# A change to a kernel

A Trainium2 kernel in Tile for eight cores. Each change is traced through the code before it is run; then its result is given, and at the end why.

## The inputs

From the reference program:

~~~python
D_MODEL = 1024
BATCH = 1
SEQ = 2048
DEPTH = 1
N_META = 16
ATT_HEAD_DIM = 128
ATT_HEADS = D_MODEL // ATT_HEAD_DIM
ATT_WIDTH = ATT_HEADS * ATT_HEAD_DIM
LRU_WIDTH = D_MODEL
LRU_BLOCK_DIM = 64
LRU_BLOCKS = LRU_WIDTH // LRU_BLOCK_DIM
MIX_WIDTH = ATT_WIDTH + LRU_WIDTH
IN_WIDTH = 4 * ATT_WIDTH + 2 * LRU_WIDTH
CONV_WIDTH = 4
LRU_C = 8.0
Q_BLOCK = 128
RMS_EPS = 1e-6
kernel_name = "hymba_stickbreak_rglru_hybrid"
_drawn_inputs = setup_float32
def setup_float32(seed: int = 0) -> dict:
    key = jax.random.key(0)
    ks = jax.random.split(key, 16)
    f32 = jnp.float32
    x = jax.random.normal(ks[0], (BATCH, SEQ, D_MODEL), f32)
    meta_tokens = jax.random.normal(ks[1], (N_META, D_MODEL), f32)
    pre_g = 1.0 + 0.02 * jax.random.normal(ks[2], (DEPTH, D_MODEL), f32)
    post_g = 1.0 + 0.02 * jax.random.normal(ks[3], (DEPTH, D_MODEL), f32)
    w_in = jax.random.normal(ks[4], (DEPTH, D_MODEL, IN_WIDTH), f32) * D_MODEL ** -0.5
    w_out = jax.random.normal(ks[5], (DEPTH, MIX_WIDTH, D_MODEL), f32) * MIX_WIDTH ** -0.5
    att_out_g = 1.0 + 0.02 * jax.random.normal(ks[6], (DEPTH, ATT_WIDTH), f32)
    lru_out_g = 1.0 + 0.02 * jax.random.normal(ks[7], (DEPTH, LRU_WIDTH), f32)
    conv_w = jax.random.normal(ks[8], (DEPTH, CONV_WIDTH, LRU_WIDTH), f32) * CONV_WIDTH ** -0.5
    conv_b = 0.1 * jax.random.normal(ks[9], (DEPTH, LRU_WIDTH), f32)
    gate_a_w = jax.random.normal(ks[10], (DEPTH, LRU_BLOCKS, LRU_BLOCK_DIM, LRU_BLOCK_DIM), f32) * LRU_BLOCK_DIM ** -0.5
    gate_a_b = 0.1 * jax.random.normal(ks[11], (DEPTH, LRU_WIDTH), f32)
    gate_x_w = jax.random.normal(ks[12], (DEPTH, LRU_BLOCKS, LRU_BLOCK_DIM, LRU_BLOCK_DIM), f32) * LRU_BLOCK_DIM ** -0.5
    gate_x_b = 0.1 * jax.random.normal(ks[13], (DEPTH, LRU_WIDTH), f32)
    a_c = jax.random.uniform(ks[14], (DEPTH, LRU_WIDTH), f32, 0.9, 0.999)
    a0 = a_c ** (1.0 / LRU_C)
    lru_lambda = jnp.log(a0) - jnp.log1p(-a0)
    return {"x": x, "meta_tokens": meta_tokens, "pre_g": pre_g, "post_g": post_g,
            "w_in": w_in, "w_out": w_out, "att_out_g": att_out_g, "lru_out_g": lru_out_g,
            "conv_w": conv_w, "conv_b": conv_b, "gate_a_w": gate_a_w, "gate_a_b": gate_a_b,
            "gate_x_w": gate_x_w, "gate_x_b": gate_x_b, "lru_lambda": lru_lambda}
def setup_float32(seed=0):
    import zlib
    import numpy as np
    out = dict(_drawn_inputs(seed))
    spreads = {}
    factors = {'pre_g': 2.768,
     'post_g': 4.242,
     'att_out_g': 5.473,
     'lru_out_g': 5.939,
     'gate_a_b': 5.026,
     'gate_x_b': 3.06}
    for name, (base, spread) in spreads.items():
        noise = np.random.default_rng([zlib.crc32(name.encode()), seed]).standard_normal(out[name].shape)
        drawn = base * np.exp(spread * noise) if base else spread * noise
        out[name] = __import__('jax').numpy.asarray(drawn.astype(out[name].dtype))
    for name, factor in factors.items():
        out[name] = (out[name] * factor).astype(out[name].dtype)
    return out
def setup_inputs():
    return {k: jnp.asarray(v).astype(jnp.bfloat16) for k, v in setup_float32(0).items()}
~~~

## The kernel

This version passes the check below.

~~~python
import ml_dtypes
import numpy as np
import concourse.bass as bass
from concourse import mybir
F32 = mybir.dt.float32
BF = mybir.dt.bfloat16
A = mybir.ActivationFunctionType
O = mybir.AluOpType
AX = mybir.AxisListType
ALL = ("core_a", "core_b", "hbm")
G = [list(range(8))]
EPS = 1e-6
NWARM = 12
SCALE = float(1.0 / np.sqrt(128.0).astype(np.float32))
def input_shard_spec():
    return {
        "conv_w": (None, None, ALL),
        "conv_b": (None, ALL),
        "gate_a_b": (None, ALL),
        "gate_x_b": (None, ALL),
        "lru_lambda": (None, ALL),
        "att_out_g": (None, ALL),
        "lru_out_g": (None, ALL),
        "gate_a_w": (None, ALL, None, None),
        "gate_x_w": (None, ALL, None, None),
    }
PIECES = ((0, 4), (4, 2), (6, 1), (7, 1))
QP = tuple(slice(32 * (j % 4), 32 * (j % 4 + n)) for j, n in PIECES)
def piece_of(i):
    j = i // 2
    p = next(p for p, (a, n) in enumerate(PIECES) if j < a + n)
    return p, 4 * (i % 2), 32 * (j - PIECES[p][0])
def kernel(tc, ins, outs):
    nc = tc.nc
    out = outs[0][0]
    x = ins["x"][0]
    with (
        tc.sbuf_pool(name="const", bufs=1) as cp,
        tc.sbuf_pool(name="work", bufs=2) as wp,
        tc.psum_pool(name="ps", bufs=2) as ps,
    ):
        ident_d = nc.inline_tensor(np.eye(128).astype(ml_dtypes.bfloat16), name="ident_d")
        qi = np.arange(128)
        mask_np = np.where(qi[None, :] < qi[:, None], 0.0, -1e30).astype(ml_dtypes.bfloat16)
        mask_d = nc.inline_tensor(mask_np, name="mask_d")
        pid = nc.sync.partition_id()
        xloc = cp.tile([128, 4, 1024], BF, name="xloc", tag="rt")
        ident = cp.tile([128, 128], BF, name="ident")
        for b, n in ((0, 1), (1, 1), (2, 2)):
            nc.scalar.dma_start(
                out=xloc[:, b : b + n], in_=x[128 * b : 128 * (b + n), :].rearrange("(b p) d -> p b d", p=128)
            )
            if b == 0:
                nc.scalar.dma_start(out=ident[:], in_=ident_d[:])
        rows = cp.tile([32, 128], BF, name="rows")
        nc.vector.memset(rows[:], 0.0)
        nc.scalar.dma_start(out=rows[0:8, :], in_=ins["pre_g"][0].rearrange("(a p) -> a p", p=128))
        xres0 = cp.tile([128, 1024], BF, name="xres0")
        xres12 = cp.tile([128, 1024], BF, name="xres12")
        xown = [(xres0 if p == 0 else xres12)[q, :] for p, q in enumerate(QP)]
        def load_own(j):
            t = xres0 if j < 4 else xres12
            nc.sync.dma_start(out=t[32 * (j % 4) : 32 * (j % 4) + 32, :], in_=x[bass.ds(pid * 32 + 256 * j, 32), :])
        prow = cp.tile([32, 128], BF, name="prow")
        nc.vector.memset(prow[:], 0.0)
        nc.gpsimd.dma_start(out=prow[8:12, :], in_=ins["conv_w"][0])
        for j, n in enumerate(["conv_b", "gate_a_b", "gate_x_b", "lru_lambda", "att_out_g", "lru_out_g"]):
            nc.gpsimd.dma_start(out=prow[12 + j : 13 + j, :], in_=ins[n][:, :])
        win = cp.tile([128, 8, 6, 128], BF, name="win")
        wv = ins["w_in"][0].rearrange("(a p) c -> p a c", p=128)
        def load_win(g):
            nc.sync.dma_start(out=win[:, :, g, :], in_=wv[:, :, bass.ds(pid * 128 + g * 1024, 128)])
        xg2 = wp.tile([128, 2048], BF, name="xg2", tag="yl")
        xg = xg2[:, 0:1024]
        nc.sync.dma_start(out=xg, in_=x[bass.ds(pid * 128 + 512, 128), :])
        load_win(0)
        load_win(1)
        xsh2 = wp.tile([128, 2048], BF, name="xsh2", tag="yl")
        xsh, xsh_h = xsh2[:, 0:1024], xsh2[:, 1024:1536]
        nc.sync.dma_start(out=xsh, in_=x[bass.ds((pid // 2) * 128 + 1536, 128), :])
        nc.sync.dma_start(out=xsh_h, in_=x[bass.ds((pid // 2) * 128 + 1536, 128), bass.ds((pid % 2) * 512, 512)])
        xm = wp.tile([16, 1024], BF, name="xm", tag="om", bufs=4)
        nc.sync.dma_start(out=xm[:, 0:1024], in_=ins["meta_tokens"][:, :])
        load_win(2)
        load_win(3)
        load_win(4)
        load_win(5)
        mask = cp.tile([128, 128], BF, name="mask")
        nc.sync.dma_start(out=mask[:], in_=mask_d[:])
        gw = {}
        for n in ("gate_a_w", "gate_x_w"):
            t = cp.tile([128, 128], BF, name=n)
            nc.vector.memset(t[:], 0.0)
            nc.sync.dma_start(out=t[0:64, 0:64], in_=ins[n][0, 0])
            nc.sync.dma_start(out=t[64:128, 64:128], in_=ins[n][0, 1])
            gw[n] = t
        for j in range(8):
            load_own(j)
        pg = cp.tile([128, 1024], BF, name="pg")
        nc.sync.dma_start(out=pg[:], in_=ins["post_g"][0:1, :].broadcast_to([128, 1024]))
        mhalf = cp.tile([128, 1], F32, name="mhalf")
        nc.vector.memset(mhalf[:], -0.5)
        epsv = cp.tile([128, 1], F32, name="epsv")
        nc.vector.memset(epsv[:], EPS)
        ones = cp.tile([128, 1], BF, name="ones")
        nc.vector.memset(ones[:], 1.0)
        u03 = cp.tile([128, 2, 4096], BF, name="u03", tag="u03")
        u0 = u03[:, 0].rearrange("p (a b t) -> p a b t", a=8, b=4)
        ag = [
            cp.tile([128, 8, 8, 128], BF, name="ag0", tag="ag0")[:],
            u03[:, 1].rearrange("p (r a t) -> p r a t", r=8, a=4),
        ]
        uTm = cp.tile([128, 8, 128], BF, name="uTm")
        nc.gpsimd.memset(uTm[:], 0.0)
        def rstd(ssum, q):
            m = wp.tile([128, 1], F32, name="rs_m", tag="rs_m")
            nc.vector.tensor_scalar(out=m[q, :], in0=ssum, scalar1=1.0 / 1024.0, scalar2=EPS, op0=O.mult, op1=O.add)
            r = wp.tile([128, 1], F32, name="rs_r", tag="rs_r", bufs=4)
            nc.gpsimd.tensor_tensor(out=r[q, :], in0=m[q, :], in1=mhalf[q, :], op=O.pow)
            return r
        def norm_sq(src, n, on_act=True):
            sq = wp.tile([n, 1024], BF, name="sq", tag="sq")
            ss = wp.tile([n, 1], F32, name="ss", tag="ss", bufs=4)
            if on_act:
                nc.scalar.activation(sq[:], src, A.Square, accum_out=ss[:])
            else:
                nc.vector.scalar_tensor_tensor(
                    out=sq[:], in0=src, scalar=1.0, in1=src, op0=O.mult, op1=O.mult, accum_out=ss[:]
                )
            return ss
        def norm_root(ss, n):
            r = wp.tile([n, 1], F32, name="nr", tag="nr", bufs=4)
            nc.scalar.activation(r[:], ss[:], A.Sqrt, scale=1.0 / 1024.0, bias=epsv[0:n, :])
            return r
        def norm_x(src, r, n, na=8):
            nc.vector.reciprocal(out=r[:], in_=r[:])
            xs = wp.tile([n, 1024], BF, name="xs", tag="xs")
            nc.vector.tensor_scalar(out=xs[:, 0 : na * 128], in0=src, scalar1=r[:, 0:1], scalar2=None, op0=O.mult)
            pt = ps.tile([128, 8, 128], BF, name="pt", tag="wT")
            for a in range(na):
                nc.tensor.transpose(pt[:, a, 0:n], xs[:, a * 128 : (a + 1) * 128], ident[0:n, 0:n])
            return pt
        def norm_out(pt, dst, n, na=8):
            nc.vector.tensor_copy(out=dst, in_=pt[:, 0:na, 0:n])
        def gather(p, un):
            with tc.collective(replica_groups=G, shared_outs=[ag[p]], sems=1, stream=f"ag{p}") as cc:
                inc = cc.remote_dma_broadcast_einops(
                    ag[p].rearrange("p r a t -> p r (a t)"),
                    un[:].rearrange("p a t -> p (a t)"),
                    remote_sem=cc.sems[0],
                    repeat="R p f -> S p R f",
                )
                cc.wait_inc(cc.sems[0], inc, acquire=[ag[p]])
        preg = cp.tile([128, 8], BF, name="preg")
        def scale_win(g, eng):
            eng.tensor_tensor(
                out=win[:, :, g, :],
                in0=win[:, :, g, :],
                in1=preg[:].unsqueeze(2).broadcast_to([128, 8, 128]),
                op=O.mult,
            )
        prm = cp.tile([128, 32], F32, name="prm")
        conv_b, ga_b, gx_b, lam, att_g, lru_g = (prm[:, 12 + j : 13 + j] for j in range(6))
        cdiag = cp.tile([128, 4, 128], BF, name="cdiag")
        c8 = cp.tile([128, 1], F32, name="c8")
        c8n = cp.tile([128, 1], F32, name="c8n")
        sp = cp.tile([128, 1], F32, name="sp")
        def params():
            prm_ps = ps.tile([128, 32], BF, name="prm_ps", tag="mm")
            nc.tensor.transpose(prm_ps[:], prow[:], ident[0:32, 0:32])
            nc.vector.tensor_copy(out=prm[:], in_=prm_ps[:])
            nc.vector.tensor_scalar(out=sp[:], in0=lam, scalar1=-1.0, scalar2=None, op0=O.mult)
            nc.vector.tensor_tensor(out=sp[:], in0=sp[:], in1=lam, op=O.max)
            nc.scalar.activation(sp[:], sp[:], A.Sigmoid)
            nc.scalar.activation(sp[:], sp[:], A.Ln)
            nc.vector.scalar_tensor_tensor(out=sp[:], in0=lam, scalar=0.0, in1=sp[:], op0=O.min, op1=O.add)
            nc.vector.tensor_scalar(out=c8[:], in0=sp[:], scalar1=-8.0, scalar2=None, op0=O.mult)
            nc.vector.tensor_scalar(out=c8n[:], in0=sp[:], scalar1=8.0, scalar2=None, op0=O.mult)
            for j in range(4):
                nc.vector.tensor_scalar(
                    out=cdiag[:, j], in0=ident[:], scalar1=prm[:, 8 + j : 9 + j], scalar2=None, op0=O.mult
                )
        wout = cp.tile([128, 16, 1024], BF, name="wout")
        wo = ins["w_out"][0].rearrange("(a p) c -> p a c", p=128)
        def load_wout():
            for h in range(2):
                nc.vector.tensor_copy(out=wout[:, 8 * h, 0:2], in_=ag[1][:, 7, 3, 126:128])
                nc.sync.dma_start(out=wout[:, h * 8 : (h + 1) * 8], in_=wo[:, h * 8 : (h + 1) * 8])
        NP = 17 * 128
        kT = cp.tile([128, NP], BF, name="kT")
        qT = cp.tile([128, 2048], BF, name="qT")
        v = cp.tile([128, 17, 128], BF, name="v")
        ga = cp.tile([128, 2048], BF, name="ga")
        gl = cp.tile([128, 2048], BF, name="gl")
        xl = cp.tile([128, 3 + 2064], BF, name="xl")
        nc.vector.memset(xl[:, 0:3], 0.0)
        def u(g, a):
            if g == 0:
                return u0[:, a]
            if g == 3:
                return ag[1][:, a // 4 :: 2, a % 4, :]
            return ag[0][:, 4 * (g - 1) : 4 * g, a, :]
        def ub(g, b, a):
            if g == 0:
                return u0[:, a, b]
            if g == 3:
                return ag[1][:, 2 * b + a // 4, a % 4, :]
            return ag[0][:, 4 * (g - 1) + b, a, :]
        def proj(which, g, use):
            p = ps.tile([128, 512], F32, name="mm", tag="mm")
            for a in range(8):
                nc.tensor.matmul(p[:], lhsT=win[:, a, which, :], rhs=u(g, a), start=a == 0, stop=a == 7)
                if a % 2 == 1 and a < 7:
                    yield
            use(p)
            yield
        def proj_meta(which):
            p = ps.tile([128, 16], F32, name="mm", tag="mm")
            for a in range(8):
                nc.tensor.matmul(p[:], lhsT=win[:, a, which, :], rhs=uTm[:, a, 112:128], start=a == 0, stop=a == 7)
            return p
        def proj_q(g):
            return proj(0, g, lambda p: nc.scalar.copy(qT[:, g * 512 : (g + 1) * 512], p[:]))
        def proj_k(g):
            return proj(1, g, lambda p: nc.scalar.copy(kT[:, 128 + g * 512 : 128 + (g + 1) * 512], p[:]))
        def proj_x(g):
            return proj(4, g, lambda p: nc.scalar.copy(xl[:, 19 + g * 512 : 19 + (g + 1) * 512], p[:]))
        def proj_v(g):
            p = ps.tile([128, 4, 128], F32, name="mm", tag="mm")
            for b in range(4):
                for a in range(8):
                    nc.tensor.matmul(p[:, b], lhsT=ub(g, b, a), rhs=win[:, a, 2, :], start=a == 0, stop=a == 7)
                if b < 3:
                    yield
            nc.vector.tensor_copy(out=v[:, 1 + 4 * g : 5 + 4 * g], in_=p[:])
            yield
        def gate(which, g, dst, gvec):
            def use(p):
                s = wp.tile([128, 512], BF, name="sg", tag="sg")
                nc.scalar.activation(s[:], p[:], A.Sigmoid)
                nc.vector.scalar_tensor_tensor(
                    out=dst[:, g * 512 : (g + 1) * 512], in0=p[:], scalar=gvec, in1=s[:], op0=O.mult, op1=O.mult
                )
            return proj(which, g, use)
        def gate_a(g):
            return gate(3, g, ga, att_g)
        def gate_l(g):
            return gate(5, g, gl, lru_g)
        mA = [cp.tile([128, 8, 16 * n + 1], F32, name=f"mA{p}") for p, (_, n) in enumerate(PIECES)]
        mL = [cp.tile([128, 8, 65], F32, name=f"mL{p}") for p in range(2)]
        for p in range(1, len(PIECES)):
            nc.gpsimd.memset(mA[p][:, :, 16 * PIECES[p][1]], 0.0)
        class Unit:
            def __init__(self, i, hi, first):
                self.i, self.hi, self.first = i, hi, first
                self.c1 = hi // 128
                self.c0 = max(0, self.c1 - 8)
                self.last = self.c0 == 0
        def units_of(i):
            hi, first = 128 * (i + 2), True
            while hi > 0:
                yield Unit(i, hi, first)
                hi, first = hi - 1024, False
        carry = {}
        def stage_z(U):
            i, hi, base = U.i, U.hi, U.c0 * 128
            prev = None if U.first else carry[i]
            w = U.w = wp.tile([128, 1024], BF, name="w", tag="w", bufs=5)
            if U.last:
                nc.gpsimd.memset(w[:, 0:112], 0.0)
            P = wp.tile([128, 1026], F32, name="P", tag="P", bufs=3)
            n1 = hi - base
            if prev is None:
                nc.gpsimd.memset(P[:, n1 : n1 + 1], 1.0)
            else:
                nc.gpsimd.tensor_copy(out=P[:, n1 : n1 + 1], in_=prev)
            for s in range(2):
                lo = max(112, base, hi - 512)
                n, l = hi - lo, lo - base
                if n <= 0:
                    break
                om = wp.tile([128, 520], F32, name="om", tag="om", bufs=4)
                z = ps.tile([128, 512], F32, name="z", tag="z")
                diag = U.first and s == 0
                nc.tensor.matmul(z[:, 0:n], lhsT=qT[:, i * 128 : (i + 1) * 128], rhs=kT[:, lo:hi], start=True, stop=not diag)
                if diag:
                    nc.tensor.matmul(z[:, n - 128 : n], lhsT=ident[:], rhs=mask[:], start=False, stop=True)
                nc.scalar.activation(om[:, 0:n], z[:, 0:n], A.Sigmoid, scale=-SCALE)
                nc.vector.tensor_tensor_scan(
                    out=P[:, l : l + n][:, ::-1],
                    data0=om[:, 0:n][:, ::-1],
                    data1=om[:, 0:n][:, ::-1],
                    initial=1.0 if prev is None else prev,
                    op0=O.mult,
                    op1=O.min,
                )
                nc.gpsimd.tensor_tensor(out=w[:, l : l + n], in0=P[:, l + 1 : l + n + 1], in1=P[:, l : l + n], op=O.subtract)
                prev = P[:, l : l + 1]
                hi = lo
            carry[i] = prev
        def stage_t(U):
            n = U.c1 - U.c0
            pt = ps.tile([128, 8, 128], BF, name="wT_ps", tag="wT")
            for c in range(n):
                nc.tensor.transpose(pt[:, c], U.w[:, c * 128 : (c + 1) * 128], ident[:])
            U.wt = wp.tile([128, 8, 128], BF, name="wt", tag="wt", bufs=3)
            if U.i >= 12 and (U.i < 15 or U.first):
                nc.scalar.copy(U.wt[:, 0:n], pt[:, 0:n])
            else:
                nc.vector.tensor_copy(out=U.wt[:, 0:n], in_=pt[:, 0:n])
        oacc = {}
        def stage_v(U):
            i, n = U.i, U.c1 - U.c0
            if U.first:
                oacc[i] = ps.tile([128, 128], F32, name="o", tag="o")
            o = oacc[i]
            for c in range(n):
                nc.tensor.matmul(
                    o[:], lhsT=v[:, U.c0 + c], rhs=U.wt[:, c], start=U.first and c == 0, stop=U.last and c == n - 1
                )
            if U.last:
                finish(o[:], i)
        pending = []
        def finish(o_ap, i):
            p, s0, t0 = piece_of(i)
            m = mA[p]
            T2 = 16 * PIECES[p][1]
            sq = wp.tile([128, 128], BF, name="osq", tag="osq")
            nc.scalar.activation(sq[:], o_ap, A.Square)
            nc.vector.tensor_tensor(
                out=m[:, s0 : s0 + 4, t0 // 2 : t0 // 2 + 16].bitcast(BF),
                in0=o_ap.rearrange("p (k t) -> p k t", k=4),
                in1=ga[:, i * 128 : (i + 1) * 128].rearrange("p (k t) -> p k t", k=4),
                op=O.mult,
            )
            if i % 2 == 1 and i // 2 in [j for j, _ in PIECES]:
                announce(rA[p], m)
            def sums():
                s = ps.tile([128, 4], F32, name="ss_ps", tag="o")
                q = slice(QP[p].start + t0, QP[p].start + t0 + 32)
                for j in range(4):
                    nc.tensor.matmul(
                        s[q, j : j + 1],
                        lhsT=sq[:, j * 32 : (j + 1) * 32],
                        rhs=ones[:],
                        start=True,
                        stop=True,
                        tile_position=(0, q.start),
                    )
                (nc.scalar.copy if i == 15 else nc.vector.tensor_copy)(out=m[q, s0 : s0 + 4, T2], in_=s[q, 0:4])
                if i % 2 == 1 and i // 2 in [j + n - 1 for j, n in PIECES]:
                    exchange(mA[p], rA[p], f"A{p}")
            pending.append(sums)
        def meta_k():
            p = proj_meta(1)
            nc.vector.tensor_copy(out=kT[:, 112:128], in_=p[:])
        def meta_x():
            p = proj_meta(4)
            nc.vector.tensor_copy(out=xl[:, 3:19], in_=p[:])
            yield
        def meta_v():
            p = ps.tile([128, 128], F32, name="mm", tag="mm")
            for a in range(8):
                nc.tensor.matmul(p[:], lhsT=uTm[:, a, :], rhs=win[:, a, 2, :], start=a == 0, stop=a == 7)
            nc.vector.tensor_copy(out=v[:, 0], in_=p[:])
        rt = cp.tile([128, 2064], F32, name="rt", tag="rt")
        it = cp.tile([128, 2064], BF, name="it")
        xc = cp.tile([128, 2064], BF, name="xc")
        av = cp.tile([128, 2064], F32, name="av")
        def lru_pieces(g):
            return ([(0, 16)] if g == 0 else []) + [(16 + g * 512, 512)]
        def lru_conv(g):
            for lo, n in lru_pieces(g):
                p = ps.tile([128, 512], F32, name="mm", tag="mm")
                for j in range(4):
                    nc.tensor.matmul(p[:, 0:n], lhsT=cdiag[:, j], rhs=xl[:, lo + j : lo + j + n], start=j == 0, stop=j == 3)
                nc.scalar.activation(xc[:, lo : lo + n], p[:, 0:n], A.Identity, bias=conv_b)
                yield
        def lru_gate(g):
            for lo, n in lru_pieces(g):
                for nm, dst, b in (("gate_a_w", av, ga_b), ("gate_x_w", it, gx_b)):
                    p = ps.tile([128, 512], F32, name="mm", tag="mm")
                    nc.tensor.matmul(p[:, 0:n], lhsT=gw[nm][:], rhs=xc[:, lo : lo + n], start=True, stop=True)
                    nc.scalar.activation(dst[:, lo : lo + n], p[:, 0:n], A.Sigmoid, bias=b)
                nc.scalar.activation(rt[:, lo : lo + n], av[:, lo : lo + n], A.Tanh, scale=c8[:, 0:1])
                nc.gpsimd.tensor_tensor(out=it[:, lo : lo + n], in0=it[:, lo : lo + n], in1=xc[:, lo : lo + n], op=O.mult)
                yield
        def lru_core():
            N = 516
            sl = [slice(j * N, (j + 1) * N) for j in range(4)]
            nc.scalar.activation(av[:], av[:], A.Exp, scale=c8n[:, 0:1])
            yield
            for c in sl:
                a2 = wp.tile([128, 520], F32, name="a2", tag="om", bufs=4)
                nc.scalar.activation(a2[:, 0:N], av[:, c], A.Square)
                nc.vector.scalar_tensor_tensor(
                    out=rt[:, c], in0=a2[:, 0:N], scalar=1.0, in1=rt[:, c], op0=O.add, op1=O.mult
                )
                yield
            nc.scalar.activation(rt[:], rt[:], A.Sqrt)
            yield
            for c in sl:
                nc.gpsimd.tensor_tensor(out=rt[:, c], in0=rt[:, c], in1=it[:, c], op=O.mult)
                nc.vector.tensor_tensor_scan(
                    out=rt[:, c],
                    data0=av[:, c],
                    data1=rt[:, c],
                    initial=0.0 if c.start == 0 else rt[:, c.start - 1 : c.start],
                    op0=O.mult,
                    op1=O.add,
                )
                yield
        def lru_finish(p):
            yield
            m = mL[p]
            sq = wp.tile([128, 1024], BF, name="lsq", tag="sq")
            c = p * 1024
            h = rt[:, 16 + c : 16 + c + 1024].rearrange("p (j s t) -> p j s t", j=4, t=32)
            nc.scalar.activation(sq[:].rearrange("p (s j t) -> p j s t", j=4, t=32), h, A.Square)
            for j in range(4):
                nc.gpsimd.tensor_tensor(
                    out=m[:, :, 16 * j : 16 * j + 16].bitcast(BF),
                    in0=h[:, j],
                    in1=gl[:, c + 256 * j : c + 256 * j + 256].rearrange("p (s t) -> p s t", t=32),
                    op=O.mult,
                )
            announce(rL[p], m)
            yield
            s = ps.tile([128, 8], F32, name="ss_ps", tag="mm")
            for i in range(8):
                nc.tensor.matmul(s[:, i : i + 1], lhsT=sq[:, i * 128 : (i + 1) * 128], rhs=ones[:], start=True, stop=True)
            nc.vector.tensor_copy(out=m[:, :, 64], in_=s[:])
            exchange(m, rL[p], f"L{p}")
            yield
        rA = [cp.tile([128, 8, 16 * n + 1], F32, name=f"rA{p}") for p, (_, n) in enumerate(PIECES)]
        rL = [cp.tile([128, 8, 65], F32, name=f"rL{p}") for p in range(2)]
        def announce(r, m):
            nc.vector.tensor_copy(out=r[:, 0, 0:1], in_=m[:, 0, 0:1])
        def exchange(m, r, name):
            with tc.collective(replica_groups=G, shared_outs=[r[:]], sems=1, stream=name) as cc:
                inc = cc.remote_dma_broadcast_einops(r[:], m[:], remote_sem=cc.sems[0], rearrange="R p S f -> S p R f")
                cc.wait_inc(cc.sems[0], inc, acquire=[r[:]])
        def scale_of(r, q, T):
            ss = wp.tile([128, 1], F32, name="tot", tag="tot")
            nc.vector.tensor_reduce(out=ss[q, :], in_=r[q, :, T // 2], axis=AX.X, op=O.add)
            return rstd(ss[q, :], q)
        ys = {}
        fins = {}
        def out_half(yi, r, q, T, w0, p):
            with tc.high_priority():
                rs = scale_of(r, q, T)
            if p is None:
                ys[yi] = wp.tile([128, 1024], F32, name=f"y{yi}", tag="yl")
            else:
                sq = wp.tile([128, 1024], BF, name="ysq", tag="sq")
                ss = wp.tile([128, 2], F32, name="yss", tag="yss")
            y = ys[yi]
            for h in range(2):
                cs = slice(h * 512, (h + 1) * 512)
                pl = ps.tile([128, 512], F32, name="mm", tag="mm")
                for s in range(8):
                    nc.tensor.matmul(
                        pl[q, :], lhsT=r[:, s, 0 : T // 2].bitcast(BF), rhs=wout[:, w0 + s, cs], start=s == 0, stop=s == 7
                    )
                    if s % 2 == 1 and s < 7:
                        yield
                with tc.high_priority():
                    if p is None:
                        nc.scalar.activation(y[q, cs], pl[q, :], A.Copy, scale=rs[q, 0:1])
                    else:
                        nc.vector.scalar_tensor_tensor(
                            out=y[q, cs], in0=pl[q, :], scalar=rs[q, 0:1], in1=y[q, cs], op0=O.mult, op1=O.add
                        )
                        nc.scalar.activation(sq[q, cs], y[q, cs], A.Square, scale=1.0 / 32.0, accum_out=ss[q, h : h + 1])
                        nc.vector.tensor_tensor(out=y[q, cs], in0=y[q, cs], in1=pg[q, cs], op=O.mult)
                yield
            if p is not None:
                out_norm(y, p, ss)
        def out_norm(y, p, ss):
            q = QP[p]
            with tc.high_priority():
                m = wp.tile([128, 1], F32, name="ym", tag="rs_m")
                nc.vector.tensor_scalar(
                    out=m[q, :], in0=ss[q, 0:1], scalar1=ss[q, 1:2], scalar2=EPS, op0=O.add, op1=O.add
                )
                r = wp.tile([128, 1], F32, name="yr", tag="rs_r", bufs=4)
                nc.gpsimd.tensor_tensor(out=r[q, :], in0=m[q, :], in1=mhalf[q, :], op=O.pow)
                res = wp.tile([128, 1024], BF, name="res", tag="xs")
                nc.vector.scalar_tensor_tensor(
                    out=res[q, :], in0=y[q, :], scalar=r[q, 0:1], in1=xown[p], op0=O.mult, op1=O.add
                )
                fi = min(p, 1)
                if fi not in fins:
                    fins[fi] = cp.tile([128, 8, 1024], BF, name=f"fin{fi}", tag=("ag0", "u03")[fi])
                fin = fins[fi][q]
                with tc.collective(replica_groups=G, shared_outs=[fin], sems=1, stream=f"f{p}") as cc:
                    inc = cc.remote_dma_broadcast_einops(fin, res[q, :], remote_sem=cc.sems[0], repeat="R p f -> S p R f")
                    cc.wait_inc(cc.sems[0], inc, acquire=[fin])
            j0, n = PIECES[p]
            for j in range(n):
                nc.sync.dma_start(
                    out=out[256 * (j0 + j) : 256 * (j0 + j) + 256, :].rearrange("(r t) d -> t r d", t=32),
                    in_=fins[fi][q.start + 32 * j : q.start + 32 * j + 32],
                )
        def out_att(p, first=False):
            return out_half(min(p, 1), rA[p], QP[p], 32 * PIECES[p][1], 0, None if first else p)
        def out_lru(i, first=False):
            return out_half(i, rL[i], QP[0], 128, 8, None if first else i)
        def run(gens):
            for g in gens:
                for _ in g:
                    pass
        def sums_now():
            while pending:
                pending.pop(0)()
        def chain(*gs):
            for g in gs:
                yield from g
        def mix(a, *bs):
            for b in bs:
                for k, _ in enumerate(b):
                    yield
                    if k % 2 == 1:
                        next(a, 0)
            for _ in a:
                pass
        ENG = mybir.EngineType
        with tc.manual_schedule(engines={ENG.PE, ENG.Activation, ENG.DVE, ENG.Pool}):
            warm = wp.tile([128, 1], F32, name="warm", tag="warm", bufs=1)
            nc.scalar.activation(warm[:], epsv[:], A.Sqrt)
            dummy = wp.tile([128, 512], BF, name="dummy", tag="sg")
            nc.vector.memset(dummy[:], 0.0)
            wps = ps.tile([128, 512], F32, name="wps", tag="mm")
            for _ in range(NWARM):
                nc.tensor.matmul(wps[:], lhsT=dummy[:, 0:128], rhs=dummy[:], start=True, stop=True)
            L = [xloc[:, b] for b in range(4)]
            ss, r, pt = [None] * 4, [None] * 4, [None] * 4
            ss[0] = norm_sq(L[0], 128)
            ss[1] = norm_sq(L[1], 128, on_act=False)
            r[0] = norm_root(ss[0], 128)
            r[1] = norm_root(ss[1], 128)
            ss[2] = norm_sq(L[2], 128)
            r[2] = norm_root(ss[2], 128)
            prm_ps = ps.tile([128, 32], BF, name="prm_ps", tag="mm")
            nc.tensor.transpose(prm_ps[:], rows[:], ident[0:32, 0:32])
            pt[0] = norm_x(L[0], r[0], 128)
            pt[1] = norm_x(L[1], r[1], 128)
            nc.vector.tensor_copy(out=preg[:], in_=prm_ps[:, 0:8])
            scale_win(0, nc.gpsimd)
            norm_out(pt[0], u0[:, :, 0], 128)
            ss[3] = norm_sq(L[3], 128)
            r[3] = norm_root(ss[3], 128)
            pt[2] = norm_x(L[2], r[2], 128)
            norm_out(pt[1], u0[:, :, 1], 128)
            ssg = norm_sq(xg, 128)
            rg = norm_root(ssg, 128)
            pt[3] = norm_x(L[3], r[3], 128)
            norm_out(pt[2], u0[:, :, 2], 128)
            ptg = norm_x(xg, rg, 128)
            norm_out(pt[3], u0[:, :, 3], 128)
            un0 = wp.tile([128, 8, 128], BF, name="un", tag="wt", bufs=3)
            norm_out(ptg, un0[:], 128)
            gather(0, un0)
            scale_win(1, nc.gpsimd)
            ssh = norm_sq(xsh, 128)
            rh = norm_root(ssh, 128)
            ssm = norm_sq(xm[:, 0:1024], 16)
            rm = norm_root(ssm, 16)
            run([proj_q(0)])
            pth = norm_x(xsh_h, rh, 128, na=4)
            scale_win(2, nc.vector)
            un1 = wp.tile([128, 4, 128], BF, name="un", tag="wt", bufs=3)
            norm_out(pth, un1[:], 128, na=4)
            gather(1, un1)
            run([proj_k(0)])
            ptm = norm_x(xm[:, 0:1024], rm, 16)
            norm_out(ptm, uTm[:, :, 112:128], 16)
            scale_win(3, nc.gpsimd)
            run([proj_v(0)])
            params()
            meta_k()
            meta_v()
            scale_win(4, nc.gpsimd)
            scale_win(5, nc.gpsimd)
        load_wout()
        fill = [
            [gate_a(0), proj_q(1), proj_k(1), proj_v(1), gate_a(1)],
            [proj_q(2), proj_k(2), meta_x(), proj_x(0), proj_x(1), lru_conv(0), proj_v(2), lru_gate(0), lru_conv(1)]
            + [gate_a(2), lru_gate(1)],
            [proj_x(2), proj_x(3), lru_conv(2), gate_l(0), lru_conv(3), lru_gate(2), gate_l(1), lru_gate(3)],
            [gate_l(3), lru_finish(1), gate_a(3), out_lru(0), out_lru(1, True), out_att(1)],
        ]
        COUNT = [20, 31, 20, 35]
        with tc.manual_schedule(engines={ENG.PE, ENG.SP}):
            LAG = 3
            units = [[U for i in range(4 * g, 4 * g + 4) for U in units_of(i)] for g in range(4)]
            flat = []
            for g in range(4):
                flow = (None for f in fill[g] for _ in f)
                n = len(units[g])
                done = 0
                for k, U in enumerate(units[g]):
                    flat.append(U)
                    want = (k + 1) * COUNT[g] // n
                    mid = (done + want) // 2
                    while done < mid and next(flow, 0) is None:
                        done += 1
                    old = flat[-1 - LAG] if len(flat) > LAG and not hasattr(flat[-1 - LAG], "wt") else None
                    if old:
                        stage_t(old)
                    stage_z(U)
                    while done < want and next(flow, 0) is None:
                        done += 1
                    sums_now()
                    if old:
                        stage_v(old)
                if g < 3:
                    for _ in flow:
                        pass
                if g == 2:
                    block = mix(chain(lru_core(), lru_finish(0)), proj_q(3), proj_k(3), proj_v(3), out_att(0, True), gate_l(2))
                    drain = flat[-LAG:]
                    late = None
                    for k, _ in enumerate(block):
                        if k % 4 == 2 and drain:
                            U = drain.pop(0)
                            stage_t(U)
                            late = U
                        if k % 4 == 0 and k > 2 and late is not None:
                            stage_v(late)
                            late = None
                            sums_now()
            for _ in flow:
                pass
            for U in flat[-LAG:]:
                stage_t(U)
                sums_now()
                stage_v(U)
            sums_now()
            run([out_att(2)])
            run([out_att(3)])
~~~

## The check

Each version is built for the chip and then run in the instruction-level simulator with its race detector on. The run must end, and the outputs must be finite and agree with the reference within bounds. A version can fail by a data race, a semaphore race, a deadlock, NaN or inf, wrong values, a read of memory that it has not written, or a refusal by the build. The simulator fills memory that was never written with NaN and refuses most reads of bytes that still belong to an earlier tile. Tile gives a tile its slot at its first write; tiles of one tag take their slots in the order in which the code first writes them, while other ready work may be reordered; a deadlock over slots is found when the kernel is built.

## Change 1, to the kernel above

~~~diff
--- before.py
+++ after.py
@@ -25,7 +25,10 @@
         "gate_x_w": (None, ALL, None, None),
     }
 PIECES = ((0, 4), (4, 2), (6, 1), (7, 1))
-QP = tuple(slice(32 * (j % 4), 32 * (j % 4 + n)) for j, n in PIECES)
+def shape_of(p):
+    T = 32 * PIECES[p][1]
+    return T, 128 // T, 8 * T
+COL = {1: 0, 2: 512, 3: 768}
 def piece_of(i):
     j = i // 2
     p = next(p for p, (a, n) in enumerate(PIECES) if j < a + n)
@@ -43,6 +46,8 @@
         qi = np.arange(128)
         mask_np = np.where(qi[None, :] < qi[:, None], 0.0, -1e30).astype(ml_dtypes.bfloat16)
         mask_d = nc.inline_tensor(mask_np, name="mask_d")
+        same = [qi[None, :] % t == qi[:, None] % t for t in (64, 32)]
+        gm_d = nc.inline_tensor(np.concatenate(same, axis=1).astype(np.float32), name="gm_d")
         pid = nc.sync.partition_id()
         xloc = cp.tile([128, 4, 1024], BF, name="xloc", tag="rt")
         ident = cp.tile([128, 128], BF, name="ident")
@@ -56,11 +61,17 @@
         nc.vector.memset(rows[:], 0.0)
         nc.scalar.dma_start(out=rows[0:8, :], in_=ins["pre_g"][0].rearrange("(a p) -> a p", p=128))
         xres0 = cp.tile([128, 1024], BF, name="xres0")
-        xres12 = cp.tile([128, 1024], BF, name="xres12")
-        xown = [(xres0 if p == 0 else xres12)[q, :] for p, q in enumerate(QP)]
-        def load_own(j):
-            t = xres0 if j < 4 else xres12
-            nc.sync.dma_start(out=t[32 * (j % 4) : 32 * (j % 4) + 32, :], in_=x[bass.ds(pid * 32 + 256 * j, 32), :])
+        xres1 = cp.tile([128, 1024], BF, name="xres1")
+        xown = [xres0[:]] + [xres1[:, COL[p] : COL[p] + shape_of(p)[2]] for p in (1, 2, 3)]
+        def load_own(p):
+            T, G_, N = shape_of(p)
+            for j in range(PIECES[p][1]):
+                for g in range(G_):
+                    k = g * T + 32 * j
+                    nc.sync.dma_start(
+                        out=xown[p][k : k + 32, :],
+                        in_=x[bass.ds(pid * 32 + 256 * (PIECES[p][0] + j), 32), g * N : g * N + N],
+                    )
         prow = cp.tile([32, 128], BF, name="prow")
         nc.vector.memset(prow[:], 0.0)
         nc.gpsimd.dma_start(out=prow[8:12, :], in_=ins["conv_w"][0])
@@ -94,8 +105,8 @@
             nc.sync.dma_start(out=t[0:64, 0:64], in_=ins[n][0, 0])
             nc.sync.dma_start(out=t[64:128, 64:128], in_=ins[n][0, 1])
             gw[n] = t
-        for j in range(8):
-            load_own(j)
+        for p in range(4):
+            load_own(p)
         pg = cp.tile([128, 1024], BF, name="pg")
         nc.sync.dma_start(out=pg[:], in_=ins["post_g"][0:1, :].broadcast_to([128, 1024]))
         mhalf = cp.tile([128, 1], F32, name="mhalf")
@@ -192,7 +203,7 @@
         v = cp.tile([128, 17, 128], BF, name="v")
         ga = cp.tile([128, 2048], BF, name="ga")
         gl = cp.tile([128, 2048], BF, name="gl")
-        xl = cp.tile([128, 3 + 2064], BF, name="xl")
+        xl = cp.tile([128, 4 + 2064], BF, name="xl")
         nc.vector.memset(xl[:, 0:3], 0.0)
         def u(g, a):
             if g == 0:
@@ -248,8 +259,6 @@
             return gate(5, g, gl, lru_g)
         mA = [cp.tile([128, 8, 16 * n + 1], F32, name=f"mA{p}") for p, (_, n) in enumerate(PIECES)]
         mL = [cp.tile([128, 8, 65], F32, name=f"mL{p}") for p in range(2)]
-        for p in range(1, len(PIECES)):
-            nc.gpsimd.memset(mA[p][:, :, 16 * PIECES[p][1]], 0.0)
         class Unit:
             def __init__(self, i, hi, first):
                 self.i, self.hi, self.first = i, hi, first
@@ -337,17 +346,21 @@
                 announce(rA[p], m)
             def sums():
                 s = ps.tile([128, 4], F32, name="ss_ps", tag="o")
-                q = slice(QP[p].start + t0, QP[p].start + t0 + 32)
-                for j in range(4):
-                    nc.tensor.matmul(
-                        s[q, j : j + 1],
-                        lhsT=sq[:, j * 32 : (j + 1) * 32],
-                        rhs=ones[:],
-                        start=True,
-                        stop=True,
-                        tile_position=(0, q.start),
-                    )
-                (nc.scalar.copy if i == 15 else nc.vector.tensor_copy)(out=m[q, s0 : s0 + 4, T2], in_=s[q, 0:4])
+                T, G_, _ = shape_of(p)
+                for g in range(G_):
+                    q = slice(g * T + t0, g * T + t0 + 32)
+                    for j in range(4):
+                        nc.tensor.matmul(
+                            s[q, j : j + 1],
+                            lhsT=sq[:, j * 32 : (j + 1) * 32],
+                            rhs=ones[:],
+                            start=True,
+                            stop=True,
+                            tile_position=(0, q.start),
+                        )
+                rows_ = [slice(0, 128)] if T == 32 else [slice(g * T + t0, g * T + t0 + 32) for g in range(G_)]
+                for q in rows_:
+                    (nc.scalar.copy if i == 15 else nc.vector.tensor_copy)(out=m[q, s0 : s0 + 4, T2], in_=s[q, 0:4])
                 if i % 2 == 1 and i // 2 in [j + n - 1 for j, n in PIECES]:
                     exchange(mA[p], rA[p], f"A{p}")
             pending.append(sums)
@@ -440,72 +453,135 @@
             with tc.collective(replica_groups=G, shared_outs=[r[:]], sems=1, stream=name) as cc:
                 inc = cc.remote_dma_broadcast_einops(r[:], m[:], remote_sem=cc.sems[0], rearrange="R p S f -> S p R f")
                 cc.wait_inc(cc.sems[0], inc, acquire=[r[:]])
-        def scale_of(r, q, T):
+        ALLP = slice(0, 128)
+        def scale_of(r, col):
             ss = wp.tile([128, 1], F32, name="tot", tag="tot")
-            nc.vector.tensor_reduce(out=ss[q, :], in_=r[q, :, T // 2], axis=AX.X, op=O.add)
-            return rstd(ss[q, :], q)
+            nc.vector.tensor_reduce(out=ss[:], in_=r[:, :, col], axis=AX.X, op=O.add)
+            return rstd(ss[:], ALLP)
         ys = {}
         fins = {}
-        def out_half(yi, r, q, T, w0, p):
+        lates = {}
+        def load_late():
+            t = cp.tile([128, 2068], BF, name="late", tag="xl")
+            lates[1], lates[2] = t[:, 0:512], t[:, 512:768]
+            lates[3] = lates[2]
+            gm = t[:, 768:1280].bitcast(F32)
+            lates["gm"] = {64: gm[:, 0:128], 32: gm[:, 128:256]}
+            nc.sync.dma_start(out=gm, in_=gm_d[:])
+            for p in (1, 2):
+                T, G_, N = shape_of(p)
+                for g in range(G_):
+                    nc.sync.dma_start(
+                        out=lates[p][g * T : g * T + T, :],
+                        in_=ins["post_g"][0:1, g * N : g * N + N].broadcast_to([T, N]),
+                    )
+        def y_of(p):
+            i = min(p, 1)
+            if i not in ys:
+                ys[i] = wp.tile([128, 1024], F32, name=f"y{i}", tag="yl")
+            return ys[i][:] if p == 0 else ys[i][:, COL[p] : COL[p] + shape_of(p)[2]]
+        def out_mm(pl, r, off, p, w0, c0, n):
+            T, G_, N = shape_of(p)
+            for s in range(8):
+                for g in range(G_):
+                    nc.tensor.matmul(
+                        pl[g * T : g * T + T, 0:n],
+                        lhsT=r[:, s, off : off + T // 2].bitcast(BF),
+                        rhs=wout[:, w0 + s, g * N + c0 : g * N + c0 + n],
+                        start=s == 0,
+                        stop=s == 7,
+                        **({} if G_ == 1 else dict(tile_position=(0, g * T))),
+                    )
+                if s % 2 == 1 and s < 7 and (n == 512 or s == 3):
+                    yield
+        def out_first(p, r, w0, col):
             with tc.high_priority():
-                rs = scale_of(r, q, T)
-            if p is None:
-                ys[yi] = wp.tile([128, 1024], F32, name=f"y{yi}", tag="yl")
+                rs = scale_of(r, col)
+            y = y_of(p)
+            for c0 in (0, 512):
+                pl = ps.tile([128, 512], F32, name="mm", tag="mm")
+                yield from out_mm(pl, r, 0, p, w0, c0, 512)
+                with tc.high_priority():
+                    nc.scalar.activation(y[:, c0 : c0 + 512], pl[:], A.Copy, scale=rs[:, 0:1])
+                yield
+        def out_lru1():
+            r = rL[1]
+            with tc.high_priority():
+                rs = scale_of(r, 64)
+            pb = ps.tile([128, 512], F32, name="mm", tag="mm")
+            yield from out_mm(pb, r, 0, 1, 8, 0, 512)
+            yield
+            pc = ps.tile([128, 512], F32, name="mm", tag="mm")
+            yield from out_mm(pc[:, 0:256], r, 32, 2, 8, 0, 256)
+            yield
+            yield from out_mm(pc[:, 256:512], r, 48, 3, 8, 0, 256)
+            sel = ps.tile([128, 4], F32, name="ss_ps", tag="o")
+            for p, k in ((1, slice(0, 64)), (2, slice(64, 96)), (3, slice(96, 128))):
+                T = shape_of(p)[0]
+                nc.tensor.matmul(sel[:, p : p + 1], lhsT=lates["gm"][T][k, :], rhs=rs[k, 0:1], start=True, stop=True)
+            rsel = wp.tile([128, 4], F32, name="rsel", tag="rsel")
+            with tc.high_priority():
+                nc.vector.tensor_copy(out=rsel[:, 1:4], in_=sel[:, 1:4])
+                nc.scalar.activation(y_of(1), pb[:], A.Copy, scale=rsel[:, 1:2])
+                nc.scalar.activation(y_of(2), pc[:, 0:256], A.Copy, scale=rsel[:, 2:3])
+                nc.scalar.activation(y_of(3), pc[:, 256:512], A.Copy, scale=rsel[:, 3:4])
+            yield
+        def out_last(p, r, w0, col, wait=0):
+            T, G_, N = shape_of(p)
+            with tc.high_priority():
+                rs = scale_of(r, col)
+            y = y_of(p)
+            sq = wp.tile([128, 1024], BF, name="ysq", tag="sq")
+            ss = wp.tile([128, 2], F32, name="yss", tag="yss")
+            pgp = pg[:] if p == 0 else lates[p]
+            for c0 in range(0, N, 512):
+                n = min(512, N)
+                cs = slice(c0, c0 + n)
+                pl = ps.tile([128, 512], F32, name="mm", tag="mm")
+                yield from out_mm(pl, r, 0, p, w0, c0, n)
+                with tc.high_priority():
+                    nc.vector.scalar_tensor_tensor(
+                        out=y[:, cs], in0=pl[:, 0:n], scalar=rs[:, 0:1], in1=y[:, cs], op0=O.mult, op1=O.add
+                    )
+                    k = c0 // 512
+                    nc.scalar.activation(sq[:, cs], y[:, cs], A.Square, scale=1.0 / 32.0, accum_out=ss[:, k : k + 1])
+                    nc.vector.tensor_tensor(out=y[:, cs], in0=y[:, cs], in1=pgp[:, cs], op=O.mult)
+                yield
+            m = wp.tile([128, 1], F32, name="ym", tag="rs_m")
+            if G_ == 1:
+                with tc.high_priority():
+                    nc.vector.tensor_scalar(
+                        out=m[:], in0=ss[:, 0:1], scalar1=ss[:, 1:2], scalar2=EPS, op0=O.add, op1=O.add
+                    )
             else:
-                sq = wp.tile([128, 1024], BF, name="ysq", tag="sq")
-                ss = wp.tile([128, 2], F32, name="yss", tag="yss")
-            y = ys[yi]
-            for h in range(2):
-                cs = slice(h * 512, (h + 1) * 512)
-                pl = ps.tile([128, 512], F32, name="mm", tag="mm")
-                for s in range(8):
-                    nc.tensor.matmul(
-                        pl[q, :], lhsT=r[:, s, 0 : T // 2].bitcast(BF), rhs=wout[:, w0 + s, cs], start=s == 0, stop=s == 7
-                    )
-                    if s % 2 == 1 and s < 7:
-                        yield
+                for _ in range(wait):
+                    yield
+                tot = ps.tile([128, 4], F32, name="ss_ps", tag="o")
+                nc.tensor.matmul(tot[:, 0:1], lhsT=lates["gm"][T], rhs=ss[:, 0:1], start=True, stop=True)
                 with tc.high_priority():
-                    if p is None:
-                        nc.scalar.activation(y[q, cs], pl[q, :], A.Copy, scale=rs[q, 0:1])
-                    else:
-                        nc.vector.scalar_tensor_tensor(
-                            out=y[q, cs], in0=pl[q, :], scalar=rs[q, 0:1], in1=y[q, cs], op0=O.mult, op1=O.add
-                        )
-                        nc.scalar.activation(sq[q, cs], y[q, cs], A.Square, scale=1.0 / 32.0, accum_out=ss[q, h : h + 1])
-                        nc.vector.tensor_tensor(out=y[q, cs], in0=y[q, cs], in1=pg[q, cs], op=O.mult)
-                yield
-            if p is not None:
-                out_norm(y, p, ss)
-        def out_norm(y, p, ss):
-            q = QP[p]
+                    nc.vector.tensor_scalar(out=m[:], in0=tot[:, 0:1], scalar1=EPS, scalar2=None, op0=O.add)
             with tc.high_priority():
-                m = wp.tile([128, 1], F32, name="ym", tag="rs_m")
-                nc.vector.tensor_scalar(
-                    out=m[q, :], in0=ss[q, 0:1], scalar1=ss[q, 1:2], scalar2=EPS, op0=O.add, op1=O.add
-                )
                 r = wp.tile([128, 1], F32, name="yr", tag="rs_r", bufs=4)
-                nc.gpsimd.tensor_tensor(out=r[q, :], in0=m[q, :], in1=mhalf[q, :], op=O.pow)
-                res = wp.tile([128, 1024], BF, name="res", tag="xs")
-                nc.vector.scalar_tensor_tensor(
-                    out=res[q, :], in0=y[q, :], scalar=r[q, 0:1], in1=xown[p], op0=O.mult, op1=O.add
-                )
-                fi = min(p, 1)
-                if fi not in fins:
-                    fins[fi] = cp.tile([128, 8, 1024], BF, name=f"fin{fi}", tag=("ag0", "u03")[fi])
-                fin = fins[fi][q]
+                nc.gpsimd.tensor_tensor(out=r[:], in0=m[:], in1=mhalf[:], op=O.pow)
+                rest = wp.tile([128, 1024], BF, name="res", tag="xs")
+                res = rest[:, 0:N]
+                nc.vector.scalar_tensor_tensor(out=res, in0=y, scalar=r[:, 0:1], in1=xown[p], op0=O.mult, op1=O.add)
+                if min(p, 1) not in fins:
+                    fins[min(p, 1)] = cp.tile([128, 8192], BF, name=f"fin{min(p, 1)}", tag=("ag0", "u03")[min(p, 1)])
+                c = 0 if p == 0 else 8 * COL[p]
+                fin = fins[min(p, 1)][:, c : c + 8 * N].rearrange("p (r d) -> p r d", r=8)
                 with tc.collective(replica_groups=G, shared_outs=[fin], sems=1, stream=f"f{p}") as cc:
-                    inc = cc.remote_dma_broadcast_einops(fin, res[q, :], remote_sem=cc.sems[0], repeat="R p f -> S p R f")
+                    inc = cc.remote_dma_broadcast_einops(fin, res, remote_sem=cc.sems[0], repeat="R p f -> S p R f")
                     cc.wait_inc(cc.sems[0], inc, acquire=[fin])
             j0, n = PIECES[p]
             for j in range(n):
-                nc.sync.dma_start(
-                    out=out[256 * (j0 + j) : 256 * (j0 + j) + 256, :].rearrange("(r t) d -> t r d", t=32),
-                    in_=fins[fi][q.start + 32 * j : q.start + 32 * j + 32],
-                )
-        def out_att(p, first=False):
-            return out_half(min(p, 1), rA[p], QP[p], 32 * PIECES[p][1], 0, None if first else p)
-        def out_lru(i, first=False):
-            return out_half(i, rL[i], QP[0], 128, 8, None if first else i)
+                for g in range(G_):
+                    k = g * T + 32 * j
+                    nc.sync.dma_start(
+                        out=out[256 * (j0 + j) : 256 * (j0 + j) + 256, g * N : g * N + N].rearrange("(r t) d -> t r d", t=32),
+                        in_=fin[k : k + 32],
+                    )
+            yield
         def run(gens):
             for g in gens:
                 for _ in g:
@@ -588,7 +664,7 @@
             [proj_q(2), proj_k(2), meta_x(), proj_x(0), proj_x(1), lru_conv(0), proj_v(2), lru_gate(0), lru_conv(1)]
             + [gate_a(2), lru_gate(1)],
             [proj_x(2), proj_x(3), lru_conv(2), gate_l(0), lru_conv(3), lru_gate(2), gate_l(1), lru_gate(3)],
-            [gate_l(3), lru_finish(1), gate_a(3), out_lru(0), out_lru(1, True), out_att(1)],
+            [gate_l(3), lru_finish(1), gate_a(3), out_last(0, rL[0], 8, 64), out_lru1(), out_last(1, rA[1], 0, 32, 2)],
         ]
         COUNT = [20, 31, 20, 35]
         with tc.manual_schedule(engines={ENG.PE, ENG.SP}):
@@ -618,7 +694,8 @@
                     for _ in flow:
                         pass
                 if g == 2:
-                    block = mix(chain(lru_core(), lru_finish(0)), proj_q(3), proj_k(3), proj_v(3), out_att(0, True), gate_l(2))
+                    load_late()
+                    block = mix(chain(lru_core(), lru_finish(0)), proj_q(3), proj_k(3), proj_v(3), out_first(0, rA[0], 0, 64), gate_l(2))
                     drain = flat[-LAG:]
                     late = None
                     for k, _ in enumerate(block):
@@ -632,10 +709,17 @@
                             sums_now()
             for _ in flow:
                 pass
+            flow = out_last(2, rA[2], 0, 16)
             for U in flat[-LAG:]:
                 stage_t(U)
                 sums_now()
+                for _ in range(2):
+                    next(flow, 0)
                 stage_v(U)
             sums_now()
-            run([out_att(2)])
-            run([out_att(3)])
+            for _ in flow:
+                pass
+            wps = ps.tile([128, 512], F32, name="wps2", tag="z")
+            for _ in range(10):
+                nc.tensor.matmul(wps[:], lhsT=ident[:], rhs=wout[:, 0, 0:512], start=True, stop=True)
+            run([out_last(3, rA[3], 0, 16)])
~~~

### Trace

1. Hunks in order.
   - `QP` gives way to `shape_of(p)` = (T, groups, N): (128,1,1024), (64,2,512), (32,4,256), (32,4,256). `COL` is added.
   - `gm_d` is a float32 [128,256] constant.
   - `xres1` replaces `xres12`, and `load_own` goes by piece.
   - `xl` grows to 2068 columns.
   - The `mA` memsets go.
   - `sums` replicates over groups.
   - `scale_of` covers all partitions.
   - `load_late` puts a tile on tag "xl".
   - `out_half` splits into `out_first`, `out_lru1` and `out_last`, with new PSUM tiles `sel` and `tot` on tag "o".
   - `fins` is sliced by columns.
   - The tail interleaves `out_last(2)` and adds ten dummy matmuls on tag "z".

2. `load_own`: does every byte of `xown` get written? For p=0, g=0, k is 0, 32, 64, 96 with 1024 columns. For p=1, k = g*64+32j covers 0, 64, 32, 96 with columns 0:512 of `xres1`. For p=2 and p=3, k is 0, 32, 64, 96 with 256 columns at 512 and 768. The source columns are `g * N`. All 128x1024 elements are written once, and closed.

3. `sums` without the memset: is a row of `mA[p][:, :, T2]` unwritten? For p=1, i=8 has t0=0 and writes rows 0:32 and 64:96 in columns 0:4. i=9 does columns 4:8. i=10 and 11 have t0=32 and write rows 32:64 and 96:128. For p=2 and 3, matmuls reach quadrants 0, 32, 64, 96, and one copy takes `s[0:128, 0:4]`. For p=0 each i writes one quadrant. Everything is covered before `exchange`. The groups use column tiles, which may share a bank; each `start` clears only its own quadrant's bits. After the exchange, row g*T+t holds the same total in each group, which is what `scale_of` needs.

4. `load_late` on tag "xl": are old readers finished, and do sizes agree? Both tiles are 2068 bf16 columns. The last readers of `xl` are the matmuls of `lru_conv(3)`; the flow of group 2 is drained by `for _ in flow: pass` before `load_late()`. Tile makes the DMAs wait for the release, and nothing earlier on PE needs them. `t[:, 768:1280].bitcast(F32)` starts at byte 1536 and holds 256 words, equal to `gm_d`. `lates[1]` is filled for rows 0:64 and 64:128, `lates[2]` in four blocks of 32. Closed.

5. `out_mm` indices. p=1 reads `r[:, s, 0:32]`, 64 bf16 columns; p=2 off 32 and p=3 off 48 in `rL[1]` read rows 64:96 and 96:128 of the LRU half. The weight columns run g*N to g*N+N. In `pc`, the second group starts after the first is complete, so clearing bits loses nothing. For p=1, 2 and 3 `rA[p]` has width 33 or 17, so columns 32 and 16 are its last.

6. Slots of "mm": `pb` and `pc` are both live until the `rsel` copy. The flow is sequential, so no third "mm" tile is asked for between; `stage_z` and `stage_t` use "z" and "wT". Slots of "o": one `oacc[i]` is live, and `sel`, `tot` or a sum takes the other. Its reader is a DVE or ScalarE copy that does not depend on later PE work. No cycle.

7. Values in `sel`: column 1 uses gm for 64 with k=0:64, giving rs[m%64]. Column 2 uses k=64:96, giving rs[64+m%32]. Column 3 uses k=96:128. These are the wanted scales arithmetically.

8. Hardware placement of the same lines: `nc.tensor.matmul(sel[:, p : p + 1], lhsT=lates["gm"][T][k, :], rhs=rs[k, 0:1], start=True, stop=True)`. The contraction starts at partitions 0, 64 and 96 with K of 64, 32 and 32. The Trainium skill states that the row tile follows the operands' SBUF start partition and that 0/32/64/96 are legal positions. So these matmuls occupy three different row tiles, and all write `sel`, one [128,4] tile in one bank, all quadrants. Is there an order among them? They follow each other on PE with no instruction or semaphore between.

9. The Trainium skill's PSUM page says different row tiles may not access one bank at the same time and that software must synchronise them; row tiles of one mode were measured colliding. The pair p=2 and p=3, rows 64:96 and 96:128, both K=32 by 128 columns, is exactly such a pair. Tile gives two TensorE instructions queue order only, which does not cover row tiles. Nothing else waits: the first reader is the copy to `rsel` after all three. The suspicion stays open and leads to a bank conflict.

10. Other row tiles: `out_mm` uses K=128 with `tile_position=(0, g * T)`, and `tot` uses K=128. Neither splits rows, so the conflict is confined to `sel`.

11. `fins[1]` columns 0:4096, 4096:6144, 6144:8192 are disjoint. Its tag "u03" is last read by `gate_a(3)`, before `out_last(1)`. `fins[0]` follows `gate_l(2)`, the last reader of `ag0`. The final DMAs read `fin[k:k+32]` after `wait_inc`.

12. The tail: the last three units all belong to i=15, since 2176 splits into 1024, 1024, 128. Piece 2 was exchanged with i=13's sums, earlier. `out_last(2)` reaches `tot` at its third step, with `oacc[15]` in the other slot. The dummy matmuls read loaded `ident` and `wout`.

13. Weighing: data flow, slots and initial writes close. What remains is the trio of row-tiled matmuls into one `sel` bank, unordered beyond the queue. It is present on every schedule, though whether the run flags it depends on the checker following row tiles. A PSUM bank conflict is the forecast failure.

Verdict before the run: it fails with a data race (chance of passing: 45 in 100).

### Result

The version failed with a data race.

~~~text
concourse.bass_interp.WorkerRaceCondition: Worker process crashed during simulation: 1 (exit code 1), 2 (exit code 1), 3 (exit code 1), 4 (exit code 1), 5 (exit code 1), 6 (exit code 1), 7 (exit code 1), 8 (exit code 1)
Worker 1 raised bass_rust.PsumBankConflict: PSUM bank conflict (core 0): PE WRITE(ss_ps_1908) and the earlier PE WRITE(ss_ps_1908) both use PSUM bank 7, partitions 0-31, and nothing orders them: the earlier instruction is PE instruction #1824 and engine PE is only synchronized with PE instructions through #1706. PSUM collision: two Tensor Engine matmuls from different row tiles (stationary operands at SBUF partitions 64 and 96, tiling mode 32x128) write the same PSUM bank quadrant (partitions 0-127 and 0-127) without ordering. The PE array runs different row tiles of one tiling mode concurrent [cut]
Prior Instruction I-1910 :  PE Matmult out=[dt.float32@ss_ps_1908_set+2:[[4, 128], [1, 1]]] in=[dt.float32@rs_r_1733_set+64:[[1, 32], [1, 1]], dt.float32@late_1295_set+66688:[[1034, 32], [1, 128]]] start_tensor_calc=True stop_tensor_calc=True tile_size=(32, 128) tile_position=(64, 0)  layer=timed_kernel
Current Instruction I-1911 :  PE Matmult out=[dt.float32@ss_ps_1908_set+3:[[4, 128], [1, 1]]] in=[dt.float32@rs_r_1733_set+96:[[1, 32], [1, 1]], dt.float32@late_1295_set+99776:[[1034, 32], [1, 128]]] start_tensor_calc=True stop_tensor_calc=True tile_size=(32, 128) tile_position=(96, 0)  update:S[PE_88]+=19 layer=timed_kernel
Prior Instruction Traceback:
File "kernel.py", line 682, in kernel
while done < mid and next(flow, 0) is None:
File "kernel.py", line 675, in <genexpr>
flow = (None for f in fill[g] for _ in f)
File "kernel.py", line 521, in out_lru1
nc.tensor.matmul(sel[:, p : p + 1], lhsT=lates["gm"][T][k, :], rhs=rs[k, 0:1], start=True, s
~~~

## Trying a fix

Steps 8 and 9 found this. The message's stationary operands at SBUF partitions 64 and 96, mode 32x128, are the `k` slices of p=2 and p=3 in `out_lru1`; outputs `+2` and `+3` are columns of `sel`, in bank 7. The repair needs one row tile: K=128, with unwanted scales zeroed.

~~~diff
--- before.py
+++ after.py
@@ -509,4 +509,8 @@
             with tc.high_priority():
                 rs = scale_of(r, 64)
+                rsm = wp.tile([128, 4], F32, name="rsm", tag="rsm", bufs=1)
+                nc.vector.memset(rsm[:], 0.0)
+                for p, k in ((1, slice(0, 64)), (2, slice(64, 96)), (3, slice(96, 128))):
+                    nc.vector.tensor_copy(out=rsm[k, p : p + 1], in_=rs[k, 0:1])
             pb = ps.tile([128, 512], F32, name="mm", tag="mm")
             yield from out_mm(pb, r, 0, 1, 8, 0, 512)
@@ -517,7 +521,7 @@
             yield from out_mm(pc[:, 256:512], r, 48, 3, 8, 0, 256)
             sel = ps.tile([128, 4], F32, name="ss_ps", tag="o")
-            for p, k in ((1, slice(0, 64)), (2, slice(64, 96)), (3, slice(96, 128))):
+            for p in (1, 2, 3):
                 T = shape_of(p)[0]
-                nc.tensor.matmul(sel[:, p : p + 1], lhsT=lates["gm"][T][k, :], rhs=rs[k, 0:1], start=True, stop=True)
+                nc.tensor.matmul(sel[:, p : p + 1], lhsT=lates["gm"][T], rhs=rsm[:, p : p + 1], start=True, stop=True)
             rsel = wp.tile([128, 4], F32, name="rsel", tag="rsel")
             with tc.high_priority():
~~~

All three products now contract over 128 partitions, so none is a partial row tile and queue order suffices. Zeros outside each `k` range leave exactly one wanted scale per output row, so the values stay those of step 7. `rsm` costs a few bytes per partition in a nearly full SBUF, and its copies wait only for `rs`, as the matmuls did. The main risk is a fault in the later `out_last(1)`, `out_last(2)` or `out_last(3)` that the stop hid. Chance of passing: 80 in 100.

The patched version passed the check.

The pass confirms that full-height contractions over `rsm` clear the conflict and that `out_last` for pieces 1 to 3 runs clean; the patched version was not run on a chip. The patch cures the fault and keeps the whole change, at the price of the tile `rsm`, one `memset` and three copies. "its copies wait only for `rs`, as the matmuls did" is false: the copies also wait for the `memset` of `rsm`, and the matmuls also waited for `lates["gm"]`. "The repair needs one row tile" is too strong: a separate PSUM bank for each row tile would also remove the conflict, though the tags "wT", "mm", "z" and "o" with two slots each already take all eight banks.

## Why change 1 failed

The Trainium skill's PSUM page decides the case: different row tiles may not access one bank at the same time, and software must order them. Before the change no matmul contracted over an offset partition slice. `out_half` applied `rs[q, 0:1]` on the partitions that held it, so nothing had to be selected.

A chip would be harmed: that page records error 1004 at four or more fp32 columns per matmul and silently wrong sums at one or two. The two matmuls that the message names are row tiles of one mode and write one column each, so silently wrong scales for pieces 2 and 3 are to be expected.

The trace in hindsight. The forecast was right, and steps 8 and 9 decided it: they find the partial row tiles and name the pair that the run reports.

Step 6 is inexact in "`pb` and `pc` are both live until the `rsel` copy": the three ScalarE activations that follow that copy still read them. Those activations wait on no later PE work, so the step's conclusion about the slots stands. The reader of `tot` is a `tensor_scalar`, not a copy, and it waits on no later PE work either. The split in step 12 holds: 17 blocks of 128 are 2176, which is 1024 + 1024 + 128.

The result settles the doubt in step 13: the checker does follow row tiles. That step's "trio" is wider than the report, which names only the matmuls of p=2 and p=3, both in mode 32x128; the matmul of p=1 has K=64 and so another tiling mode. The patched version keeps the replicated sums, the reuse of tag "xl" and the column-tiled `out_mm`, and it passes, which agrees with the closings of steps 3, 4 and 5.

To carry over. When a change adds matmuls whose stationary operands are partition slices starting at different multiples of 32, check whether they write the same PSUM bank quadrant; TensorE queue order does not separate row tiles of one tiling mode.
